# A change to a kernel

A Trainium2 kernel in Tile. Each change is traced through the code before it is run; then its result is given, and at the end why.

## The inputs

From the reference program:

~~~python
D_MODEL = 4096
BATCH = 1
SEQ = 256
DEPTH = 1
MIX_W = D_MODEL
HEAD_DIM = 128
ATTN_W = MIX_W // 2
CONV_W = MIX_W - ATTN_W
N_ATTN_HEADS = ATTN_W // HEAD_DIM
N_CONV_GROUPS = CONV_W // HEAD_DIM
BLOCK = 256
TOPK = 3
QCHUNK = 32
CONV_WIDTH = 3
NUM_BUCKETS = 32
MAX_DISTANCE = 128
EPS = 1e-6
PROJ_W = 4 * ATTN_W + 4 * CONV_W
kernel_name = "hymba_moba_shortconv_t5bias"
_drawn_inputs = setup_inputs
def setup_inputs(seed: int = 0) -> dict:
    key = jax.random.key(seed)
    ks = jax.random.split(key, 8)
    x = jax.random.normal(ks[0], (BATCH, SEQ, D_MODEL), jnp.float32)
    norm_gain = 1.0 + 0.02 * jax.random.normal(ks[1], (DEPTH, D_MODEL), jnp.float32)
    w_in = jax.random.normal(ks[2], (DEPTH, D_MODEL, PROJ_W), jnp.float32) * D_MODEL ** -0.5
    conv_w = jax.random.normal(ks[3], (DEPTH, CONV_WIDTH, CONV_W), jnp.float32) * CONV_WIDTH ** -0.5
    w_out = jax.random.normal(ks[4], (DEPTH, ATTN_W + CONV_W, D_MODEL), jnp.float32) * (ATTN_W + CONV_W) ** -0.5
    rel_bias = 0.5 * jax.random.normal(ks[5], (NUM_BUCKETS, N_ATTN_HEADS), jnp.float32)
    final_gain = 1.0 + 0.02 * jax.random.normal(ks[6], (D_MODEL,), jnp.float32)
    return {"x": x, "norm_gain": norm_gain, "w_in": w_in, "conv_w": conv_w,
            "w_out": w_out, "rel_bias": rel_bias, "final_gain": final_gain}
def setup_inputs(seed=0):
    import zlib
    import numpy as np
    out = dict(_drawn_inputs(seed))
    spreads = {}
    factors = {'norm_gain': 3.477, 'final_gain': 7.926, 'rel_bias': 5.913}
    for name, (base, spread) in spreads.items():
        noise = np.random.default_rng([zlib.crc32(name.encode()), seed]).standard_normal(out[name].shape)
        drawn = base * np.exp(spread * noise) if base else spread * noise
        out[name] = jnp.asarray(drawn.astype(out[name].dtype))
    for name, factor in factors.items():
        out[name] = (out[name] * factor).astype(out[name].dtype)
    return out
~~~

## The kernel

This version passes the check below.

~~~python
from contextlib import ExitStack
import numpy as np
import concourse.bass as bass
import concourse.tile as tile
from concourse import mybir
from concourse._compat import with_exitstack
from concourse.masks import make_identity
F32 = mybir.dt.float32
F32R = mybir.dt.float32r
BF16 = mybir.dt.bfloat16
AF = mybir.ActivationFunctionType
ALU = mybir.AluOpType
AX = mybir.AxisListType
P = 128
S = 256
D = 4096
KT = D // P
NQ = KT // 2
H = 16
HG = 4
NDP = 4
EPS = 1e-6
SCALE = 128 ** -0.5
MASKED = -1e30
B = 512
QUAD = 4 * B
WARM = 12
AHEAD = 2
RING = 3
SLOT = 4
LO = 4
HI = 2
AHEAD_HI = 8
LEAD = 2
KEPT = 13
BUCKETS = 32
COPIES = 32
EDGES = [16, 19, 21, 24, 27, 31, 35, 40, 46, 52, 59, 67, 77, 87, 99, 113]
SEVEN = frozenset((0, 2, 3, 5, 7, 8, 10, 12))
FIRST = (1, 3, 5, 7, 0, 9, 2, 11, 4, 8, 6, 10, 13, 12, 14, 15)
USUAL = (0, 1, 2, 3, 4, 5, 6, 7, 8, 9, 10, 11, 12, 13, 14, 15)
N_PAIRS = 16
PAIRS = [x for g in range(4) for x in (((0, 1), g), ((2, 3), g))]
PAIRS += [x for g in range(4) for x in (((4, 6), g), ((7, 5), g))]
ORDERS = [FIRST] + [USUAL] * (N_PAIRS - 1) + [FIRST] + [USUAL] * (NDP - 1)
SEVENS = [SEVEN] * (N_PAIRS + NDP)
SEVENS[0] = SEVENS[N_PAIRS] = SEVEN - {0, 2, 3, 5, 7}
SEVENS[1] = SEVEN - {0, 2, 3, 5}
SEVENS[N_PAIRS + 1] = SEVEN - {0, 2}
RAISE = {(1, 3): 7, (1, 5): 0, (1, 7): 2, (1, 9): 3, (1, 11): 5,
         (N_PAIRS, 6): 3, (N_PAIRS, 8): 5, (N_PAIRS, 11): 7, (N_PAIRS + 1, 5): 0, (N_PAIRS + 1, 7): 2}
M_AT = {(15, 3): 1, (15, 5): 3, (15, 7): 5, (15, 8): 7, (15, 9): 0, (15, 10): 9, (15, 11): 2,
        (15, 13): 11, (15, 14): 4, (15, 15): 8, (16, 0): 6, (16, 2): 10, (16, 3): 13, (16, 5): 12,
        (16, 7): 14, (16, 9): 15}
@with_exitstack
def hymba_layer(ctx: ExitStack, tc: tile.TileContext, xT, xres, gain, w, convw, wout,
                relb, onehot, fgain, out):
    nc = tc.nc
    PSUM = bass.MemoryType.PSUM
    ps_ = ctx.enter_context(tc.tile_pool(name="ps", bufs=1, space=PSUM))
    dram = ctx.enter_context(tc.tile_pool(name="dram", bufs=1, space=bass.MemoryType.DRAM))
    const = ctx.enter_context(tc.tile_pool(name="const", bufs=1, side="left"))
    g_sb = const.tile([P, KT], F32, name="g_sb")
    ident = const.tile([P, P], F32, name="ident")
    make_identity(nc, ident)
    rT = const.tile([P, 2], F32, name="rT")
    rQ = const.tile([P, 2], F32, name="rQ")
    cw = const.tile([P, 16, 3], F32, name="cw")
    sx = const.tile([P, 2, NDP], F32, name="sx")
    ss = const.tile([P, 2, 2 * NDP], F32, name="ss")
    const.tile([P, 8], F32, name="pad")
    bias_d = dram.tile([H, COPIES, 384], F32, name="bias_d")
    m_d = dram.tile([NQ, P, 4 * P], F32, name="m_d")
    kt = ctx.enter_context(tc.tile_pool(name="kt", bufs=1, side="left"))
    wp = ctx.enter_context(tc.tile_pool(name="wp", bufs=1, side="left"))
    ep = ctx.enter_context(tc.tile_pool(name="ep", bufs=1, side="left"))
    right = ExitStack()
    pool = right.enter_context(tc.tile_pool(name="attn", bufs=1, side="right"))
    cur = {"pool": pool}
    def bank(n):
        return ps_.tile([P, 512], F32, name=f"p{n}")
    zero = pool.tile([P, 512], BF16, name="zero", tag="qk", bufs=2)
    nc.vector.memset(zero, 0.0)
    warm = bank(1)
    for _ in range(WARM):
        nc.tensor.matmul(warm, zero[:, :P], zero, start=True, stop=True)
    spare = const.tile([P, 2], F32, name="spare")
    nc.scalar.copy(spare, zero[:, :2])
    A = {}
    def operands(q):
        A[q] = kt.tile([P, 7 if q in SEVEN else 4, 2, P], F32R, name=f"k{q}")
        return A[q]
    def sums_of(c):
        for dst, a, b, op in ((4, 0, 2, ALU.subtract), (5, 4, 1, ALU.subtract),
                              (6, 3, 5, ALU.add), (0, 1, 0, ALU.subtract)):
            nc.vector.tensor_tensor(c[:, dst], c[:, a], c[:, b], op)
    def parts(dst, c):
        nc.scalar.copy(dst[:, :, 0], c)
        nc.vector.tensor_tensor(dst[:, :, 1], c, dst[:, :, 0].bitcast(F32), ALU.subtract)
    def x_load(q):
        xr = pool.tile([P, 2, S], F32, name="xr", tag="pt", bufs=4)
        nc.sync.dma_start(xr, xT[q].rearrange("p (k t) -> p k t", k=2))
        return xr
    def x_scaled(q, xr):
        c = ep.tile([P, 8, P], F32, name="c", bufs=2)
        for j in range(2):
            nc.scalar.activation(c[:, 2 * j:2 * j + 2], xr[:, j].rearrange("p (a b) -> p a b", a=2),
                                 AF.Copy, scale=g_sb[:, 2 * q + j:2 * q + j + 1])
        return c
    def x_parts(q, xr):
        dst = operands(q)
        if q in SEVENS[0]:
            c = x_scaled(q, xr)
            sums_of(c)
            parts(dst, c[:, :7])
            return
        for j in range(2):
            d, xk = dst[:, 2 * j:2 * j + 2], xr[:, j].rearrange("p (a b) -> p a b", a=2)
            g = g_sb[:, 2 * q + j:2 * q + j + 1]
            nc.scalar.activation(d[:, :, 0], xk, AF.Copy, scale=g)
            nc.vector.scalar_tensor_tensor(d[:, :, 1], xk, g, d[:, :, 0].bitcast(F32),
                                           op0=ALU.mult, op1=ALU.subtract)
    def m_load(q):
        c = ep.tile([P, 8, P], F32, name="c", bufs=2)
        nc.sync.dma_start(c[:, :4], m_d[q].rearrange("p (a b) -> p a b", a=4))
        return c
    def m_parts(q, c):
        dst = operands(q)
        if q in SEVENS[N_PAIRS]:
            sums_of(c)
            parts(dst, c[:, :7])
        else:
            parts(dst[:, :4], c[:, :4])
    def made_up(q, c):
        sums_of(c)
        parts(A[q][:, 4:7], c[:, 4:7])
        parts(A[q][:, :1], c[:, :1])
    def squares(n):
        p, t = divmod(n, 2)
        xq = pool.tile([P, 2, B], F32, name="xq", tag="qk"[t]).rearrange("p n c -> p (n c)")
        nc.sync.dma_start(xq, xres[p][:, t * 2 * B:(t + 1) * 2 * B])
        nc.scalar.activation(xq, xq, AF.Square, accum_out=sx[:, t, p:p + 1])
    def rsqrt(dst, ps, n):
        v = const.tile([P, n], F32, name="rs_v", tag=f"rs_v{n}")
        s = const.tile([P, n], F32, name="rs_s", tag=f"rs_s{n}")
        nc.vector.tensor_scalar(v, ps, 1.0 / D, EPS, op0=ALU.mult, op1=ALU.add)
        nc.scalar.activation(s, v, AF.Sqrt)
        nc.vector.reciprocal(dst, s)
        nc.vector.tensor_tensor(s, dst, dst, ALU.mult)
        nc.vector.tensor_tensor(s, s, v, ALU.mult)
        nc.vector.tensor_scalar(s, s, -0.5, 1.5, op0=ALU.mult, op1=ALU.add)
        nc.vector.tensor_tensor(dst, dst, s, ALU.mult)
    def token_scale():
        s2 = const.tile([P, 2], F32, name="s2x")
        nc.vector.tensor_reduce(s2, sx, axis=AX.X, op=ALU.add)
        rsqrt(rT, s2, 2)
        nc.vector.tensor_scalar(rQ, rT, SCALE, None, op0=ALU.mult)
    def r_(t):
        return rT[:, t:t + 1]
    def bias_rows():
        tab = pool.tile([BUCKETS + 1, H], F32, name="tab", tag="lg", bufs=2)
        nc.vector.memset(tab, MASKED)
        nc.sync.dma_start(tab[:BUCKETS], relb)
        oh = pool.tile([BUCKETS + 1, 384], F32, name="oh", tag="bt", bufs=2)
        nc.sync.dma_start(oh, onehot)
        ps = bank(5)
        nc.tensor.matmul(ps[:H, :384], tab, oh, start=True, stop=True)
        row = pool.tile([H, 384], F32, name="row", tag="lg", bufs=2)
        nc.vector.tensor_copy(row, ps[:H, :384])
        return row
    def bias_store(row):
        nc.sync.dma_start(bias_d, row[:, None, :].to_broadcast([H, COPIES, 384]))
    V, Z, Q, K, QK, SM, PT, AM, BT, MT = [{} for _ in range(10)]
    def bias_load(h):
        if h >= H:
            return
        bt = BT[h] = pool.tile([P, 384], F32, name="bt", bufs=2)
        base = bias_d.offset + h * COPIES * 384
        for a in range(0, P, COPIES):
            for c0, c1, at in ((0, S, P - 1), (S, 384, S - 1)):
                nc.sync.dma_start(bt[a:a + COPIES, c0:c1],
                                  bass.AP(tensor=bias_d.tensor, offset=base + at - a,
                                          ap=[[383, COPIES], [1, c1 - c0]]))
    def turn(h, n):
        g, c = h // HG, (h % HG) * P
        ps = bank(n)
        for i, src in enumerate((Q, K)):
            for t in range(2):
                nc.tensor.transpose(ps[:, i * S + t * P:i * S + (t + 1) * P], src[g][:, t, c:c + P], ident)
        QK[h] = pool.tile([P, 512], F32, name="qk", bufs=2)
        nc.scalar.copy(QK[h], ps)
    def scores(h, n):
        qk, bt = QK.pop(h), BT.pop(h)
        ps = bank(n)
        nc.tensor.matmul(ps[:, :S], qk[:, P:S], qk[:, S:], start=True, stop=True)
        nc.tensor.matmul(ps[:, S:384], qk[:, :P], qk[:, S:384], start=True, stop=True)
        lg = pool.tile([P, 384], F32, name="lg", bufs=2)
        nc.vector.tensor_tensor(lg, ps[:, :384], bt, ALU.add)
        bias_load(h + 2)
        st = pool.tile([P, 6], F32, name="st", bufs=5)
        for i, (a, b) in enumerate(((0, S), (S, 384))):
            nc.vector.tensor_reduce(st[:, i:i + 1], lg[:, a:b], axis=AX.X, op=ALU.max, negate=True)
            nc.scalar.activation(lg[:, a:b], lg[:, a:b], AF.Exp, bias=st[:, i:i + 1],
                                 accum_out=st[:, 2 + i:3 + i])
        nc.vector.reciprocal(st[:, 4:6], st[:, 2:4])
        SM[h] = lg, st
    def probs(h, n):
        ps = bank(n)
        lg, st = SM[h]
        for j in range(3):
            nc.tensor.transpose(ps[:, j * P:(j + 1) * P], lg[:, j * P:(j + 1) * P], ident)
        PT[h] = pool.tile([P, 2 * S], F32, name="pt", bufs=4)[:, :384]
        nc.scalar.copy(PT[h], ps[:, :384])
    def values(h, n):
        g, c = h // HG, (h % HG) * P
        v, pt = V[g][:, :, c:c + P], PT.pop(h)
        st = SM.pop(h)[1]
        ps = bank(n)
        nc.tensor.matmul(ps[:, :P], pt[:, S:], v[:, 0], start=True, stop=True)
        nc.tensor.matmul(ps[:, P:S], pt[:, :P], v[:, 0], start=True, stop=False)
        nc.tensor.matmul(ps[:, P:S], pt[:, P:S], v[:, 1], start=False, stop=True)
        AM[h] = pool.tile([P, 2, P], F32, name="am", bufs=2)
        for t in range(2):
            nc.vector.scalar_tensor_tensor(AM[h][:, t], ps[:, t * P:(t + 1) * P], st[:, 5 - t:6 - t],
                                           Z[g][:, t, c:c + P], op0=ALU.mult, op1=ALU.mult)
    def m_tile(k):
        if k % 2 == 0:
            if k < H:
                t = ep.tile([P, 8, P], F32, name="c", bufs=2)[:, :4].rearrange("p (k a) c -> p k (a c)", k=2)
            else:
                t = cur["pool"].tile([P, 2, S], F32, name="mt", bufs=2)
            MT[k // 2] = t
        return MT[k // 2][:, k % 2]
    def m_store(k):
        if k % 2:
            nc.sync.dma_start(m_d[k // 2], MT.pop(k // 2).rearrange("p k t -> p (k t)"))
    def mixed(h, n):
        am = AM.pop(h)
        ps = bank(n)
        for t in range(2):
            nc.tensor.transpose(ps[:, t * P:(t + 1) * P], am[:, t], ident)
        nc.scalar.copy(m_tile(h), ps[:, :S])
        m_store(h)
    cv = {}
    right2 = ExitStack()
    def open_conv():
        right.close()
        cur["pool"] = right2.enter_context(tc.tile_pool(name="conv", bufs=1, side="right"))
        nc.sync.dma_start(cw, convw)
    def conv(k, n):
        j = (k % 4) * P
        s, b = cv["s"][:, :, j:j + P], cv["b"][:, :, j:j + P]
        ps = bank(n)
        for t in range(2):
            nc.tensor.transpose(ps[:, t * P:(t + 1) * P], s[:, t], ident)
        for t in range(2):
            nc.tensor.transpose(ps[:, S + t * P:S + (t + 1) * P], b[:, t], ident)
        y = cur["pool"].tile([P, S], F32, name="y", bufs=2)
        nc.scalar.activation(y, ps[:, :S], AF.Copy, scale=cw[:, k, 2:3])
        for i in (1, 2):
            nc.vector.scalar_tensor_tensor(y[:, i:], ps[:, :S - i], cw[:, k, 2 - i:3 - i], y[:, i:],
                                           op0=ALU.mult, op1=ALU.add)
        nc.vector.tensor_tensor(m_tile(16 + k), ps[:, S:], y, ALU.mult)
        m_store(16 + k)
    ENDS = ((3, 1, 1, "v"), (2, 1, 0, "e"), (4, 0, 0, "u"), (8, 0, 1, "w"))
    def early(acc):
        e, v, u, w_ = (ep.tile([P, B], F32, name=f"e{i}") for i in range(4))
        nc.scalar.copy(e, acc[1])
        nc.vector.tensor_tensor(v, acc[6], e, ALU.add)
        nc.vector.tensor_tensor(u, acc[7], v, ALU.add)
        nc.vector.tensor_tensor(v, acc[5], v, ALU.subtract)
        nc.vector.tensor_tensor(w_, acc[5], u, ALU.subtract)
        return {"e": e, "v": v, "u": u, "w": w_}
    def scaled(es, rows):
        for _, t, n, name in ENDS:
            nc.scalar.activation(es[name], es[name], AF.Copy, scale=rows[n][:, t:t + 1])
    def scaled(e, r):
        nc.scalar.activation(e, e, AF.Copy, scale=r)
    def two_done(dsts, rows):
        acc, es = cur["acc"], cur["es"]
        for b_, t, n, name in ENDS:
            nc.vector.scalar_tensor_tensor(dsts[n][:, t], acc[b_], rows[n][:, t:t + 1], es[name],
                                           op0=ALU.mult, op1=ALU.add)
    def qk_end(g):
        Q[g], K[g] = (pool.tile([P, 2, B], F32, name=x) for x in "qk")
        two_done((Q[g], K[g]), (rQ, rT))
    def vz_end(g):
        V[g], Z[g] = (pool.tile([P, 2, B], F32, name=x, tag=y) for x, y in ("vq", "zk"))
        two_done((V[g], Z[g]), (rT, rT))
        nc.scalar.activation(Z[g], Z[g], AF.Silu)
    def hc_end(g):
        if g == 0:
            open_conv()
        h, s = cur["pool"].tile([P, 2, B], F32, name="ch", tag="hz"), cur["pool"].tile([P, 2, B], F32, name="s")
        cv["s"] = s
        two_done((h, s), (rT, rT))
        nc.vector.tensor_tensor(s, s, h, ALU.mult)
    def zb_end(g):
        z, b = cur["pool"].tile([P, 2, B], F32, name="cz", tag="hz"), cur["pool"].tile([P, 2, B], F32, name="b")
        cv["b"] = b
        two_done((z, b), (rT, rT))
        nc.scalar.activation(z, z, AF.Silu)
        nc.vector.tensor_tensor(b, b, z, ALU.mult)
    fin = {}
    def open_out():
        right2.close()
        fin["pool"] = ctx.enter_context(tc.tile_pool(name="fin", bufs=1, side="right"))
        fin["hg"] = fin["pool"].tile([P, 2, D], F32, name="hg")
        out_load(0)
    def out_load(p):
        nc.sync.dma_start(fin["hg"][:, :, 2 * p * B:2 * (p + 1) * B], xres[p].rearrange("p (t f) -> p t f", t=2))
    def gain_load(p):
        gf = fin["gf"] = ep.tile([P, 8, P], F32, name="c", bufs=2).rearrange("p n c -> p (n c)")
        nc.sync.dma_start(gf, bass.AP(tensor=fgain.tensor, offset=fgain.offset + p * 2 * B,
                                      ap=[[0, P], [1, 2 * B]]))
    def row_of(p, t, n):
        c = 2 * p + n
        return fin["hg"][:, t, c * B:(c + 1) * B]
    def out_early(p, acc):
        v, u = (ep.tile([P, B], F32, name=f"e{i}") for i in range(2))
        x11, x12, x21, x22 = row_of(p, 1, 0), row_of(p, 1, 1), row_of(p, 0, 0), row_of(p, 0, 1)
        nc.scalar.copy(v, acc[1])
        nc.vector.tensor_tensor(x11, x11, v, ALU.add)
        nc.vector.tensor_tensor(v, acc[6], v, ALU.add)
        nc.vector.tensor_tensor(u, acc[7], v, ALU.add)
        nc.vector.tensor_tensor(v, acc[5], v, ALU.subtract)
        nc.vector.tensor_tensor(x12, x12, v, ALU.add)
        nc.vector.tensor_tensor(x21, x21, u, ALU.add)
        nc.vector.tensor_tensor(u, acc[5], u, ALU.subtract)
        nc.vector.tensor_tensor(x22, x22, u, ALU.add)
        gain_load(p)
    def out_end(p, ts=(1, 0), accs=(2, 3, 4, 8)):
        for b_, t, n, _ in ENDS:
            if t not in ts or b_ not in accs:
                continue
            hh = row_of(p, t, n)
            nc.vector.tensor_tensor(hh, cur["acc"][b_], hh, ALU.add)
            sq = ep.tile([P, B], F32, name=f"e{2 + n}")
            nc.scalar.activation(sq, hh, AF.Square, accum_out=ss[:, t, 2 * p + n:2 * p + n + 1])
            nc.vector.tensor_tensor(hh, hh, fin["gf"][:, n * B:(n + 1) * B], ALU.mult)
    def finish(t):
        s2 = const.tile([P, 1], F32, name="s2", bufs=2)
        nc.vector.tensor_reduce(s2, ss[:, t], axis=AX.X, op=ALU.add)
        rf = const.tile([P, 1], F32, name="rf", bufs=2)
        rsqrt(rf, s2, 1)
        for n, (a, b) in enumerate(((0, 512), (512, 1024), (1024, 2048), (2048, 3072), (3072, 4096))):
            row = fin["hg"][:, t, a:b]
            if n == 2:
                nc.scalar.activation(row, row, AF.Copy, scale=rf)
            else:
                nc.vector.tensor_scalar(row, row, rf, None, op0=ALU.mult)
            nc.sync.dma_start(out[t * P:(t + 1) * P, a:b], row)
    quads = [(p, i, q) for p, order in enumerate(ORDERS) for i, q in enumerate(order)]
    raws, xrs, halves, sums, kept_at = {}, {}, {}, {}, []
    def load(n):
        if n >= len(quads):
            return
        p, i, q = quads[n]
        raw = raws[n] = wp.tile([P, QUAD], F32, name="raw", bufs=AHEAD + 1)
        src = w[n] if n < w.shape[0] else wout[n - w.shape[0]]
        if p == 0:
            if i == 0:
                nc.scalar.dma_start(g_sb, gain)
                xr = xrs[q] = pool.tile([P, 2, S], F32, name="xr", tag="pt", bufs=4)
                for j, engine in enumerate((nc.sync, nc.scalar)):
                    engine.dma_start(xr[:, j], xT[q][:, j * S:(j + 1) * S])
            else:
                xrs[q] = x_load(q)
        if n < LEAD:
            for j in range(4):
                nc.sync.dma_start(raw[:, j * B:(j + 1) * B], src[:, j * B:(j + 1) * B])
        else:
            nc.sync.dma_start(raw, src)
    def units_of(n):
        p, i, q = quads[n]
        if q in SEVENS[p]:
            return [(n, "raw", 1, (((1, 1),), ((6, 3),), ((3, 2),))),
                    (n, "sum", 0, (((4, 5),), ((0, 7),))),
                    (n, "sum", 2, (((5, 6),), ((2, 4),)))]
        a, b = (((1, 3), (0, 8)), ((1, 2), (0, 4))), (((3, 3), (2, 8)), ((3, 2), (2, 4)))
        if n < LEAD or p == N_PAIRS + NDP - 1 and i >= KEPT:
            return [(n, "raw", 0, a), (n, "raw", 2, b)]
        return [(n, "raw", 0, a + b)]
    units = [u for n in range(len(quads)) for u in units_of(n)]
    def split(u):
        n, kind, at, products = units[u]
        first = u == 0 or units[u - 1][0] != n
        p, i, q = quads[n]
        if first:
            load(n + AHEAD)
            if p == 0:
                x_parts(q, xrs.pop(q))
            if q in SEVENS[p]:
                raw = raws[n].rearrange("p (b c) -> p b c", b=4)
                t = sums[n] = wp.tile([P, 4, B], F32, name="sum")
                nc.vector.tensor_tensor(t[:, :2], raw[:, 1:3], raw[:, :1].to_broadcast([P, 2, B]), ALU.add)
                nc.vector.tensor_tensor(t[:, 2], t[:, 0], raw[:, 2], ALU.add)
                nc.vector.tensor_tensor(t[:, 3], t[:, 2], raw[:, 3], ALU.add)
        src = raws[n] if kind == "raw" else sums[n].rearrange("p b c -> p (b c)")
        m = len(products) * B
        src = src[:, at * B:at * B + m]
        if p == N_PAIRS + NDP - 1 and i >= KEPT:
            spot = USUAL[2 * len(kept_at):]
            kept_at.append(u)
            hi, lo = (kt.tile([P, 7 if k in SEVEN else 4, 2, P], F32R, name=f"k{k}")
                      .rearrange("p n h c -> p (n h c)") for k in spot[:2])
        else:
            hi = wp.tile([P, SLOT * B], F32R, name="hi", bufs=RING)
            lo = wp.tile([P, SLOT * B], F32R, name="lo", bufs=RING)
        step = B if n < LEAD else m if m < 4 * B else LO * B
        for a in range(0, m, step):
            half = step if step < 2 * HI * B else HI * B
            for b in range(a, a + step, half):
                nc.scalar.copy(hi[:, b:b + half], src[:, b:b + half])
            c = slice(a, a + step)
            nc.vector.tensor_tensor(lo[:, c], src[:, c], hi[:, c].bitcast(F32), ALU.subtract)
        halves[u] = hi, lo
    def tasks_of(p):
        t = {}
        def put(at, f, *a):
            t.setdefault(at, []).append((f, a))
        if p < 8 and p % 2:
            for j, (at, banks) in enumerate(zip(((4, 7, 14), (6, 10, 17), (9, 13, 20), (12, 16, 23)),
                                                ((1, 7, 5), (6, 1, 6), (5, 7, 7), (6, 1, 5)))):
                for f, a_, n in zip((turn, scores, probs), at, banks):
                    put(a_, f, p // 2 * HG + j, n)
        elif 2 <= p <= 8:
            for j, (at, banks) in enumerate(zip(((4, 8), (8, 12), (12, 16), (16, 20)),
                                                ((1, 7), (6, 5), (1, 7), (6, 5)))):
                for f, a_, n in zip((values, mixed), at, banks):
                    put(a_, f, (p - 2) // 2 * HG + j, n)
        elif p == N_PAIRS + 1:
            put(8, nc.scalar.activation, spare[:, :1], ss[:, 0, :1], AF.Sqrt)
        elif p in (10, 12, 14):
            for j in range(4):
                put(4 + 5 * j, conv, (p - 10) // 2 * 4 + j, (1, 6, 7, 5)[j])
        return t
    ENDERS = ([x for g in range(4) for x in ((qk_end, g), (vz_end, g))]
              + [x for g in range(4) for x in ((hc_end, g), (zb_end, g))])
    m_order = list(M_AT.values())
    m_raw = {}
    acc = {}
    for n in range(AHEAD):
        load(n)
    split(0)
    split(1)
    last_seven = [max(i for i, q in enumerate(o) if q in SEVENS[p]) for p, o in enumerate(ORDERS)]
    plan = {}
    for u, (n, kind, at, products) in enumerate(units):
        for pr in products:
            for a_, b_ in pr:
                plan.setdefault((quads[n][0], b_), []).append((u, a_))
    first_of = {pb: x[0] for pb, x in plan.items()}
    last_of = {pb: x[-1] for pb, x in plan.items()}
    def block(u, hi, lo, b0, a_, b_, what="hl"):
        p, i, q = quads[units[u][0]]
        h_, l_ = hi[:, b0 * B:(b0 + 1) * B], lo[:, b0 * B:(b0 + 1) * B]
        s0, s1 = first_of[p, b_] == (u, a_), last_of[p, b_] == (u, a_)
        if s0 and "h" in what:
            acc[b_] = bank(b_)
        a, b = A[q][:, a_, 0], A[q][:, a_, 1]
        if "h" in what:
            nc.tensor.matmul(acc[b_], a, h_, start=s0, stop=False)
            nc.tensor.matmul(acc[b_], b, h_, start=False, stop=False)
        if "l" in what:
            nc.tensor.matmul(acc[b_], a, l_, start=False, stop=s1)
    behind, tasks, kept, raised = None, {}, [], {}
    for u, (n, kind, at, products) in enumerate(units):
        p, i, q = quads[n]
        if u + 2 < len(units):
            split(u + 2)
        start_of_quad = u == 0 or units[u - 1][0] != n
        end_of_quad = u + 1 == len(units) or units[u + 1][0] != n
        if start_of_quad and i == 0:
            behind, tasks = None, {}
            if p == N_PAIRS:
                behind = 0
                tasks = {5 + 5 * j: [(conv, (12 + j, (1, 6, 7, 5)[j]))] for j in range(4)}
                tasks[22] = [(open_out, ())]
            elif p > N_PAIRS:
                out_load(p - N_PAIRS)
        hi, lo = halves.pop(u)
        late = u in kept_at
        if late:
            kept.append((u, hi, lo, products))
        todo = [(b0, a_, b_) for b0, pr in enumerate(products) for a_, b_ in pr
                if not (late and b_ in (3, 2))]
        g = AHEAD_HI if len(products) > 2 and not late else 1
        for j0 in range(0, len(todo), g):
            for x in todo[j0:j0 + g] if g > 1 else ():
                block(u, hi, lo, *x, what="h")
            for x in todo[j0:j0 + g]:
                block(u, hi, lo, *x, what="l" if g > 1 else "hl")
                if behind is not None:
                    behind += 1
                    for f, args in tasks.pop(behind, []):
                        f(*args)
        if not end_of_quad:
            continue
        if p == 0:
            if 4 <= i < 4 + 2 * NDP:
                squares(i - 4)
            if i == 0:
                row = bias_rows()
            if i == 12:
                token_scale()
        if p == 1 and i in (0, 4, 5):
            if i:
                bias_load(i - 4)
            else:
                bias_store(row)
        if i == last_seven[p]:
            assert not tasks
            behind, tasks = 0, tasks_of(p)
            if p < N_PAIRS:
                es = cur["es"] = early(acc)
                rows = (rQ if p < 8 and p % 2 == 0 else rT, rT)
                for j, (_, t, c, name) in enumerate(ENDS):
                    tasks.setdefault(5 + 3 * j, []).append((scaled, (es[name], rows[c][:, t:t + 1])))
            else:
                out_early(p - N_PAIRS, acc)
        if (p, i) in M_AT:
            if not m_raw:
                m_raw[M_AT[p, i]] = m_load(M_AT[p, i])
            at = m_order.pop(0)
            assert at == M_AT[p, i]
            m_parts(at, m_raw.pop(at))
            if m_order:
                m_raw[m_order[0]] = m_load(m_order[0])
        if (p, i + 1) in RAISE:
            q = RAISE[p, i + 1]
            raised[q] = x_load(q) if p < N_PAIRS else m_load(q)
        if (p, i) in RAISE:
            q = RAISE[p, i]
            made_up(q, x_scaled(q, raised.pop(q)) if p < N_PAIRS else raised.pop(q))
        if i == NQ - 1:
            assert not tasks, (p, tasks)
            cur["acc"] = dict(acc)
            if p < N_PAIRS:
                ENDERS[p][0](ENDERS[p][1])
            elif p < N_PAIRS + NDP - 1:
                out_end(p - N_PAIRS)
    out_end(NDP - 1, (0,))
    finish(0)
    for acc_ in (3, 2):
        for u, hi, lo, products in kept:
            for b0, pr in enumerate(products):
                for a_, b_ in pr:
                    if b_ == acc_:
                        block(u, hi, lo, b0, a_, b_)
        out_end(NDP - 1, (1,), (acc_,))
    finish(1)
_OUTS = [((S, D), "float32")]
def _layout(x, norm_gain, w_in, conv_w, w_out, rel_bias, final_gain):
    def blocks(src, order, c1, c2):
        b1, b2 = src[:, :, c1:c1 + B], src[:, :, c2:c2 + B]
        return [np.concatenate((b2[2 * q], b1[2 * q], b2[2 * q + 1], b1[2 * q + 1]), axis=1) for q in order]
    w = w_in[0].reshape(KT, P, 4 * 4096)
    w_quads = []
    for p, ((c1, c2), g) in enumerate(PAIRS):
        w_quads += blocks(w, ORDERS[p], c1 * 2048 + g * B, c2 * 2048 + g * B)
    w_quads = np.stack(w_quads)
    wo = w_out[0].reshape(KT, P, D)
    wo_quads = []
    for p in range(NDP):
        wo_quads += blocks(wo, ORDERS[N_PAIRS + p], 2 * p * B, (2 * p + 1) * B)
    wo_quads = np.stack(wo_quads)
    dist = 255 - np.arange(384)
    bucket = np.where(dist < 0, BUCKETS,
                      np.where(dist < 16, dist, 15 + np.searchsorted(EDGES, dist, side="right")))
    onehot = (bucket[None, :] == np.arange(BUCKETS + 1)[:, None]).astype(np.float32)
    return {
        "xT": x[0].T.reshape(NQ, 2, P, S).transpose(0, 2, 1, 3).reshape(NQ, P, 2 * S),
        "xres": x[0].reshape(2, P, NDP, 2 * B).transpose(2, 1, 0, 3).reshape(NDP, P, 4 * B),
        "gain": norm_gain[0].reshape(KT, P).T,
        "w": w_quads,
        "convw": conv_w[0].reshape(3, 16, P).transpose(2, 1, 0),
        "wout": wo_quads,
        "relb": rel_bias,
        "onehot": onehot,
        "fgain": final_gain,
    }
def kernel(**inputs):
    import concourse.bacc as _bacc
    from concourse.bass_utils import run_bass_kernel_spmd as _run
    laid = _layout(**{k: np.asarray(v) for k, v in inputs.items()})
    nc = _bacc.Bacc("TRN2", target_bir_lowering=False, num_devices=1,
                    dynamic_dma_scratch_size=1024)
    arrays, args = {}, []
    for name, a in laid.items():
        a = np.ascontiguousarray(a)
        arrays[f"in_{name}_dram"] = a
        args.append(nc.dram_tensor(f"in_{name}_dram", a.shape, mybir.dt.from_np(a.dtype),
                                   kind="ExternalInput").ap())
    for i, (shape, dtype) in enumerate(_OUTS):
        dt = mybir.dt.from_np(np.dtype(dtype))
        args.append(nc.dram_tensor(f"out_{i}_dram", shape, dt, kind="ExternalOutput").ap())
    with tile.TileContext(nc) as tc:
        hymba_layer(tc, *args)
    r = _run(nc, [arrays], core_ids=[0])
    return r.results[0]["out_0_dram"][None]
~~~

## The check

Each version is built for the chip and then run in the instruction-level simulator with its race detector on. The run must end, and the outputs must be finite and agree with the reference within bounds. A version can fail by a data race, a semaphore race, a deadlock, NaN or inf, wrong values, a read of memory that it has not written, or a refusal by the build. The simulator fills memory that was never written with NaN and refuses most reads of bytes that still belong to an earlier tile. Tile gives a tile its slot at its first write; tiles of one tag take their slots in the order in which the code first writes them, while other ready work may be reordered; a deadlock over slots is found when the kernel is built. The race detector takes semaphore waits and drains, with what follows from them, as order. Queue order serves between TensorE's matmuls and transposes, except in the row-tile case below; on another engine it does not order a compute instruction's write after an earlier compute instruction's read, whatever the distance. It also counts as data races, when nothing orders them, two engines on one PSUM bank and 32-partition quadrant, reads included; two matmuls from different row tiles of one tiling mode into one bank and quadrant; and two Pool instructions in which different Q7 cores both read or both write the same 16 partitions, the cores being counted from each operand's start partition. A wait on an engine's compute instruction covers its earlier compute instructions. Most reads of SBUF or PSUM bytes last written under another tensor's name are refused, padding included.

## Change 1, to the kernel above

~~~diff
--- before.py
+++ after.py
@@ -24,31 +24,49 @@
 MASKED = -1e30
 B = 512
 QUAD = 4 * B
-WARM = 12
+WARM = 10
+PRE_FROM = 2
+T1S = 4
+T1_AT = 30
 AHEAD = 2
+PATS = {"7": "PSPSPSPSPSPSPSPP", "8": "PSPSSPSPSSPSPSPP", "n": "PSPSPSPSSPSPSPSP",
+        "9": "PSSPSSPSPSSPSSPP", "m": "PSSPSPSSPSPSSPSP",  "e": "PSPSPSPSPSPSSPPP"}
+KIND = "01999999" "9m9m9m9m" "077e"
 RING = 3
 SLOT = 4
 LO = 4
 HI = 2
+OUT_AT = (12, 18, 20, 26, 30, 40)
+TS = (5, 7, 9, 11)
 AHEAD_HI = 8
 LEAD = 2
 KEPT = 13
 BUCKETS = 32
 COPIES = 32
 EDGES = [16, 19, 21, 24, 27, 31, 35, 40, 46, 52, 59, 67, 77, 87, 99, 113]
-SEVEN = frozenset((0, 2, 3, 5, 7, 8, 10, 12))
-FIRST = (1, 3, 5, 7, 0, 9, 2, 11, 4, 8, 6, 10, 13, 12, 14, 15)
-USUAL = (0, 1, 2, 3, 4, 5, 6, 7, 8, 9, 10, 11, 12, 13, 14, 15)
+SEVEN = (0, 2, 4, 6, 8, 10, 12, 14, 11)
+EIGHT = (1, 3, 5, 7, 9, 13, 15)
+FIRST0 = (1, 3, 5, 7, 0, 9, 2, 8, 4, 10, 6, 12, 11, 14, 13, 15)
+FIRST = (1, 3, 5, 7, 0, 9, 2, 8, 4, 10, 6, 12, 11, 14, 13, 15)
+SECOND = (0, 1, 2, 4, 3, 6, 5, 8, 7, 10, 9, 12, 11, 14, 13, 15)
+SWAP = {1: 2, 2: 1, 3: 5, 5: 3, 4: 6, 6: 4, 7: 8, 8: 7}
 N_PAIRS = 16
 PAIRS = [x for g in range(4) for x in (((0, 1), g), ((2, 3), g))]
 PAIRS += [x for g in range(4) for x in (((4, 6), g), ((7, 5), g))]
-ORDERS = [FIRST] + [USUAL] * (N_PAIRS - 1) + [FIRST] + [USUAL] * (NDP - 1)
-SEVENS = [SEVEN] * (N_PAIRS + NDP)
-SEVENS[0] = SEVENS[N_PAIRS] = SEVEN - {0, 2, 3, 5, 7}
-SEVENS[1] = SEVEN - {0, 2, 3, 5}
-SEVENS[N_PAIRS + 1] = SEVEN - {0, 2}
-RAISE = {(1, 3): 7, (1, 5): 0, (1, 7): 2, (1, 9): 3, (1, 11): 5,
-         (N_PAIRS, 6): 3, (N_PAIRS, 8): 5, (N_PAIRS, 11): 7, (N_PAIRS + 1, 5): 0, (N_PAIRS + 1, 7): 2}
+def in_order(pattern, seven, eight):
+    a, b = iter(seven), iter(eight)
+    return tuple(next(a) if x == "S" else next(b) for x in pattern)
+def of(pattern):
+    n = pattern.count("S")
+    return in_order(pattern, SEVEN[:n], EIGHT + SEVEN[n:]), set(SEVEN[:n])
+ORDERS, SEVENS = zip(*([(FIRST0, {8, 10, 12, 14}), (SECOND, {4, 6, 8, 10, 12, 14})]
+                       + [of(PATS[k]) for k in KIND[2:N_PAIRS]]
+                       + [(FIRST, {8, 10, 12, 14})] + [of(PATS[k]) for k in KIND[N_PAIRS + 1:]]))
+BOTH = {q for q in range(NQ) for a, b in ((0, N_PAIRS), (N_PAIRS, N_PAIRS + NDP)) for p in range(a, b)
+        if q in SEVENS[p] and any(q not in SEVENS[x] for x in range(p, b))}
+SIZES = [8 if q in BOTH else 7 if any(q in x for x in SEVENS) else 4 for q in range(NQ)]
+RAISE = {(1, 1): 4, (1, 3): 6, (1, 11): 0, (1, 12): 2, (1, 13): 11,
+         (N_PAIRS, 6): 0, (N_PAIRS, 8): 2, (N_PAIRS, 10): 4, (N_PAIRS, 12): 6}
 M_AT = {(15, 3): 1, (15, 5): 3, (15, 7): 5, (15, 8): 7, (15, 9): 0, (15, 10): 9, (15, 11): 2,
         (15, 13): 11, (15, 14): 4, (15, 15): 8, (16, 0): 6, (16, 2): 10, (16, 3): 13, (16, 5): 12,
         (16, 7): 14, (16, 9): 15}
@@ -67,7 +85,7 @@
     rQ = const.tile([P, 2], F32, name="rQ")
     cw = const.tile([P, 16, 3], F32, name="cw")
     sx = const.tile([P, 2, NDP], F32, name="sx")
-    ss = const.tile([P, 2, 2 * NDP], F32, name="ss")
+    ss = const.tile([P, 2, NDP + 1], F32, name="ss")
     const.tile([P, 8], F32, name="pad")
     bias_d = dram.tile([H, COPIES, 384], F32, name="bias_d")
     m_d = dram.tile([NQ, P, 4 * P], F32, name="m_d")
@@ -76,9 +94,9 @@
     ep = ctx.enter_context(tc.tile_pool(name="ep", bufs=1, side="left"))
     right = ExitStack()
     pool = right.enter_context(tc.tile_pool(name="attn", bufs=1, side="right"))
-    cur = {"pool": pool}
+    cur = {"pool": pool, "p": 0}
     def bank(n):
-        return ps_.tile([P, 512], F32, name=f"p{n}")
+        return ps_.tile([P, 512], F32, name=f"p{SWAP[n] if cur['p'] % 2 else n}")
     zero = pool.tile([P, 512], BF16, name="zero", tag="qk", bufs=2)
     nc.vector.memset(zero, 0.0)
     warm = bank(1)
@@ -87,12 +105,14 @@
     spare = const.tile([P, 2], F32, name="spare")
     nc.scalar.copy(spare, zero[:, :2])
     A = {}
+    def g_at(q):
+        return 7 if q in BOTH else 0
     def operands(q):
-        A[q] = kt.tile([P, 7 if q in SEVEN else 4, 2, P], F32R, name=f"k{q}")
+        A[q] = kt.tile([P, SIZES[q], 2, P], F32R, name=f"k{q}")
         return A[q]
-    def sums_of(c):
-        for dst, a, b, op in ((4, 0, 2, ALU.subtract), (5, 4, 1, ALU.subtract),
-                              (6, 3, 5, ALU.add), (0, 1, 0, ALU.subtract)):
+    def sums_of(q, c):
+        for dst, a, b, op in ((4, 0, 2, ALU.add), (5, 4, 1, ALU.subtract),
+                              (6, 3, 5, ALU.subtract), (g_at(q), 0, 1, ALU.subtract)):
             nc.vector.tensor_tensor(c[:, dst], c[:, a], c[:, b], op)
     def parts(dst, c):
         nc.scalar.copy(dst[:, :, 0], c)
@@ -111,8 +131,8 @@
         dst = operands(q)
         if q in SEVENS[0]:
             c = x_scaled(q, xr)
-            sums_of(c)
-            parts(dst, c[:, :7])
+            sums_of(q, c)
+            parts(dst, c[:, :SIZES[q]])
             return
         for j in range(2):
             d, xk = dst[:, 2 * j:2 * j + 2], xr[:, j].rearrange("p (a b) -> p a b", a=2)
@@ -127,14 +147,14 @@
     def m_parts(q, c):
         dst = operands(q)
         if q in SEVENS[N_PAIRS]:
-            sums_of(c)
-            parts(dst, c[:, :7])
+            sums_of(q, c)
+            parts(dst, c[:, :SIZES[q]])
         else:
             parts(dst[:, :4], c[:, :4])
     def made_up(q, c):
-        sums_of(c)
+        sums_of(q, c)
         parts(A[q][:, 4:7], c[:, 4:7])
-        parts(A[q][:, :1], c[:, :1])
+        parts(A[q][:, g_at(q):g_at(q) + 1], c[:, g_at(q):g_at(q) + 1])
     def squares(n):
         p, t = divmod(n, 2)
         xq = pool.tile([P, 2, B], F32, name="xq", tag="qk"[t]).rearrange("p n c -> p (n c)")
@@ -146,8 +166,9 @@
         nc.vector.tensor_scalar(v, ps, 1.0 / D, EPS, op0=ALU.mult, op1=ALU.add)
         nc.scalar.activation(s, v, AF.Sqrt)
         nc.vector.reciprocal(dst, s)
-        nc.vector.tensor_tensor(s, dst, dst, ALU.mult)
-        nc.vector.tensor_tensor(s, s, v, ALU.mult)
+        for i in range(n):
+            nc.vector.scalar_tensor_tensor(s[:, i:i + 1], dst[:, i:i + 1], v[:, i:i + 1], dst[:, i:i + 1],
+                                           op0=ALU.mult, op1=ALU.mult)
         nc.vector.tensor_scalar(s, s, -0.5, 1.5, op0=ALU.mult, op1=ALU.add)
         nc.vector.tensor_tensor(dst, dst, s, ALU.mult)
     def token_scale():
@@ -255,31 +276,27 @@
             nc.tensor.transpose(ps[:, t * P:(t + 1) * P], s[:, t], ident)
         for t in range(2):
             nc.tensor.transpose(ps[:, S + t * P:S + (t + 1) * P], b[:, t], ident)
-        y = cur["pool"].tile([P, S], F32, name="y", bufs=2)
+        y = cur["pool"].tile([P, S], F32, name="y", bufs=4)
         nc.scalar.activation(y, ps[:, :S], AF.Copy, scale=cw[:, k, 2:3])
         for i in (1, 2):
             nc.vector.scalar_tensor_tensor(y[:, i:], ps[:, :S - i], cw[:, k, 2 - i:3 - i], y[:, i:],
                                            op0=ALU.mult, op1=ALU.add)
         nc.vector.tensor_tensor(m_tile(16 + k), ps[:, S:], y, ALU.mult)
         m_store(16 + k)
-    ENDS = ((3, 1, 1, "v"), (2, 1, 0, "e"), (4, 0, 0, "u"), (8, 0, 1, "w"))
+    ENDS = ((3, 1, 1), (2, 1, 0), (4, 0, 0), (8, 0, 1))
     def early(acc):
-        e, v, u, w_ = (ep.tile([P, B], F32, name=f"e{i}") for i in range(4))
-        nc.scalar.copy(e, acc[1])
-        nc.vector.tensor_tensor(v, acc[6], e, ALU.add)
-        nc.vector.tensor_tensor(u, acc[7], v, ALU.add)
-        nc.vector.tensor_tensor(v, acc[5], v, ALU.subtract)
-        nc.vector.tensor_tensor(w_, acc[5], u, ALU.subtract)
-        return {"e": e, "v": v, "u": u, "w": w_}
-    def scaled(es, rows):
-        for _, t, n, name in ENDS:
-            nc.scalar.activation(es[name], es[name], AF.Copy, scale=rows[n][:, t:t + 1])
+        es = cur["es"] = ep.tile([P, 4, B], F32, name="es")
+        nc.scalar.copy(es[:, 0], acc[1])
+        nc.vector.tensor_tensor(es[:, 1], acc[6], es[:, 0], ALU.add)
+        nc.vector.tensor_tensor(es[:, 2], acc[7], es[:, 1], ALU.add)
+        nc.vector.tensor_tensor(es[:, 1::2], acc[5][:, None, :].to_broadcast([P, 2, B]), es[:, 1:3], ALU.subtract)
+    def part(t, n):
+        return cur["es"][:, 2 * (1 - t) + n]
     def scaled(e, r):
         nc.scalar.activation(e, e, AF.Copy, scale=r)
     def two_done(dsts, rows):
-        acc, es = cur["acc"], cur["es"]
-        for b_, t, n, name in ENDS:
-            nc.vector.scalar_tensor_tensor(dsts[n][:, t], acc[b_], rows[n][:, t:t + 1], es[name],
+        for b_, t, n in ENDS:
+            nc.vector.scalar_tensor_tensor(dsts[n][:, t], cur["acc"][b_], rows[n][:, t:t + 1], part(t, n),
                                            op0=ALU.mult, op1=ALU.add)
     def qk_end(g):
         Q[g], K[g] = (pool.tile([P, 2, B], F32, name=x) for x in "qk")
@@ -313,31 +330,31 @@
         gf = fin["gf"] = ep.tile([P, 8, P], F32, name="c", bufs=2).rearrange("p n c -> p (n c)")
         nc.sync.dma_start(gf, bass.AP(tensor=fgain.tensor, offset=fgain.offset + p * 2 * B,
                                       ap=[[0, P], [1, 2 * B]]))
-    def row_of(p, t, n):
-        c = 2 * p + n
-        return fin["hg"][:, t, c * B:(c + 1) * B]
+    def row_of(p, t):
+        return fin["hg"][:, t, 2 * p * B:2 * (p + 1) * B]
+    def pair_of(t):
+        return cur["es"][:, 2 * (1 - t):2 * (2 - t)].rearrange("p n c -> p (n c)")
     def out_early(p, acc):
-        v, u = (ep.tile([P, B], F32, name=f"e{i}") for i in range(2))
-        x11, x12, x21, x22 = row_of(p, 1, 0), row_of(p, 1, 1), row_of(p, 0, 0), row_of(p, 0, 1)
-        nc.scalar.copy(v, acc[1])
-        nc.vector.tensor_tensor(x11, x11, v, ALU.add)
-        nc.vector.tensor_tensor(v, acc[6], v, ALU.add)
-        nc.vector.tensor_tensor(u, acc[7], v, ALU.add)
-        nc.vector.tensor_tensor(v, acc[5], v, ALU.subtract)
-        nc.vector.tensor_tensor(x12, x12, v, ALU.add)
-        nc.vector.tensor_tensor(x21, x21, u, ALU.add)
-        nc.vector.tensor_tensor(u, acc[5], u, ALU.subtract)
-        nc.vector.tensor_tensor(x22, x22, u, ALU.add)
+        early(acc)
+        if p == NDP - 1:
+            for t in (0, 1):
+                added(p, t)
         gain_load(p)
-    def out_end(p, ts=(1, 0), accs=(2, 3, 4, 8)):
-        for b_, t, n, _ in ENDS:
-            if t not in ts or b_ not in accs:
-                continue
-            hh = row_of(p, t, n)
-            nc.vector.tensor_tensor(hh, cur["acc"][b_], hh, ALU.add)
-            sq = ep.tile([P, B], F32, name=f"e{2 + n}")
-            nc.scalar.activation(sq, hh, AF.Square, accum_out=ss[:, t, 2 * p + n:2 * p + n + 1])
-            nc.vector.tensor_tensor(hh, hh, fin["gf"][:, n * B:(n + 1) * B], ALU.mult)
+    def out_end(p):
+        for b_, t, n in ENDS:
+            nc.vector.tensor_tensor(part(t, n), cur["acc"][b_], part(t, n), ALU.add)
+    def added(p, t):
+        nc.vector.tensor_tensor(row_of(p, t), row_of(p, t), pair_of(t), ALU.add)
+    def squared(p, t):
+        nc.scalar.activation(pair_of(t), row_of(p, t), AF.Square, accum_out=ss[:, t, p:p + 1])
+    def gained(p, t):
+        nc.vector.tensor_tensor(row_of(p, t), row_of(p, t), fin["gf"], ALU.mult)
+    def last_end(t, accs):
+        for b_, t_, n in ENDS:
+            if t_ == t and b_ in accs:
+                row = row_of(NDP - 1, t)[:, n * B:(n + 1) * B]
+                nc.vector.tensor_tensor(row, cur["acc"][b_], row, ALU.add)
+                nc.scalar.activation(part(t, n), row, AF.Square, accum_out=ss[:, t, NDP - 1 + n:NDP + n])
     def finish(t):
         s2 = const.tile([P, 1], F32, name="s2", bufs=2)
         nc.vector.tensor_reduce(s2, ss[:, t], axis=AX.X, op=ALU.add)
@@ -347,36 +364,53 @@
             row = fin["hg"][:, t, a:b]
             if n == 2:
                 nc.scalar.activation(row, row, AF.Copy, scale=rf)
+            elif n == 4:
+                nc.vector.scalar_tensor_tensor(row, row, rf, fin["gf"], op0=ALU.mult, op1=ALU.mult)
             else:
                 nc.vector.tensor_scalar(row, row, rf, None, op0=ALU.mult)
             nc.sync.dma_start(out[t * P:(t + 1) * P, a:b], row)
     quads = [(p, i, q) for p, order in enumerate(ORDERS) for i, q in enumerate(order)]
     raws, xrs, halves, sums, kept_at = {}, {}, {}, {}, []
+    PRE = [n for n, (p, i, q) in enumerate(quads) if q in SEVENS[p] and p >= PRE_FROM]
+    t1_d = dram.tile([T1S, P, B], F32, name="t1_d")
+    t1s, t1_next = {}, [0]
+    def source(n):
+        return w[n] if n < w.shape[0] else wout[n - w.shape[0]]
+    def first_sum(n):
+        t1 = t1s[n] = t1_d[PRE.index(n) % T1S]
+        nc.sync.dma_start(t1, source(n)[:, :B])
+        nc.gpsimd.dma_start(t1, source(n)[:, B:2 * B], accum_op=ALU.add)
     def load(n):
         if n >= len(quads):
             return
         p, i, q = quads[n]
         raw = raws[n] = wp.tile([P, QUAD], F32, name="raw", bufs=AHEAD + 1)
-        src = w[n] if n < w.shape[0] else wout[n - w.shape[0]]
+        src = source(n)
         if p == 0:
             if i == 0:
                 nc.scalar.dma_start(g_sb, gain)
                 xr = xrs[q] = pool.tile([P, 2, S], F32, name="xr", tag="pt", bufs=4)
-                for j, engine in enumerate((nc.sync, nc.scalar)):
-                    engine.dma_start(xr[:, j], xT[q][:, j * S:(j + 1) * S])
+                nc.scalar.dma_start(xr[:, 1], xT[q][:, S:])
             else:
                 xrs[q] = x_load(q)
         if n < LEAD:
             for j in range(4):
                 nc.sync.dma_start(raw[:, j * B:(j + 1) * B], src[:, j * B:(j + 1) * B])
+                if n == 0 and j == 0:
+                    nc.sync.dma_start(xrs[q][:, 0], xT[q][:, :S])
+        elif n in PRE:
+            nc.sync.dma_start(raw[:, :B], t1s.pop(n))
+            nc.sync.dma_start(raw[:, B:], src[:, B:])
         else:
             nc.sync.dma_start(raw, src)
+        if n >= T1_AT and len(t1s) < T1S - 1 and t1_next[0] < len(PRE):
+            first_sum(PRE[t1_next[0]])
+            t1_next[0] += 1
     def units_of(n):
         p, i, q = quads[n]
         if q in SEVENS[p]:
-            return [(n, "raw", 1, (((1, 1),), ((6, 3),), ((3, 2),))),
-                    (n, "sum", 0, (((4, 5),), ((0, 7),))),
-                    (n, "sum", 2, (((5, 6),), ((2, 4),)))]
+            return [(n, "raw", 0, (((4, 5),), ((1, 1),), ((6, 3),), ((3, 2),))),
+                    (n, "sum", 0, (((5, 6),), ((g_at(q), 7),), ((2, 4),)))]
         a, b = (((1, 3), (0, 8)), ((1, 2), (0, 4))), (((3, 3), (2, 8)), ((3, 2), (2, 4)))
         if n < LEAD or p == N_PAIRS + NDP - 1 and i >= KEPT:
             return [(n, "raw", 0, a), (n, "raw", 2, b)]
@@ -392,17 +426,19 @@
                 x_parts(q, xrs.pop(q))
             if q in SEVENS[p]:
                 raw = raws[n].rearrange("p (b c) -> p b c", b=4)
-                t = sums[n] = wp.tile([P, 4, B], F32, name="sum")
-                nc.vector.tensor_tensor(t[:, :2], raw[:, 1:3], raw[:, :1].to_broadcast([P, 2, B]), ALU.add)
-                nc.vector.tensor_tensor(t[:, 2], t[:, 0], raw[:, 2], ALU.add)
-                nc.vector.tensor_tensor(t[:, 3], t[:, 2], raw[:, 3], ALU.add)
+                k = sum(x in SEVENS[p] for x in ORDERS[p][:i])
+                t = sums[n] = (cur["pool"] if k % 2 and p < N_PAIRS else wp).tile([P, 3, B], F32, name="sum")
+                if n not in PRE:
+                    nc.vector.tensor_tensor(raw[:, 0], raw[:, 0], raw[:, 1], ALU.add)
+                nc.vector.tensor_tensor(t[:, 0], raw[:, 0], raw[:, 2], ALU.subtract)
+                nc.vector.tensor_tensor(t[:, 1:], raw[:, 1::2], t[:, :1].to_broadcast([P, 2, B]), ALU.subtract)
         src = raws[n] if kind == "raw" else sums[n].rearrange("p b c -> p (b c)")
         m = len(products) * B
         src = src[:, at * B:at * B + m]
         if p == N_PAIRS + NDP - 1 and i >= KEPT:
-            spot = USUAL[2 * len(kept_at):]
+            spot = ORDERS[p][2 * len(kept_at):]
             kept_at.append(u)
-            hi, lo = (kt.tile([P, 7 if k in SEVEN else 4, 2, P], F32R, name=f"k{k}")
+            hi, lo = (kt.tile([P, SIZES[k], 2, P], F32R, name=f"k{k}")
                       .rearrange("p n h c -> p (n h c)") for k in spot[:2])
         else:
             hi = wp.tile([P, SLOT * B], F32R, name="hi", bufs=RING)
@@ -420,21 +456,35 @@
         def put(at, f, *a):
             t.setdefault(at, []).append((f, a))
         if p < 8 and p % 2:
-            for j, (at, banks) in enumerate(zip(((4, 7, 14), (6, 10, 17), (9, 13, 20), (12, 16, 23)),
-                                                ((1, 7, 5), (6, 1, 6), (5, 7, 7), (6, 1, 5)))):
-                for f, a_, n in zip((turn, scores, probs), at, banks):
-                    put(a_, f, p // 2 * HG + j, n)
+            for at, f, j, n in ((4, turn, 0, 1), (5, turn, 1, 6), (6, scores, 0, 7), (8, scores, 1, 5),
+                                (9, turn, 2, 1), (11, probs, 0, 6), (12, turn, 3, 7), (13, scores, 2, 5),
+                                (14, probs, 1, 1), (15, scores, 3, 6)):
+                put(at, f, p // 2 * HG + j, n)
         elif 2 <= p <= 8:
-            for j, (at, banks) in enumerate(zip(((4, 8), (8, 12), (12, 16), (16, 20)),
-                                                ((1, 7), (6, 5), (1, 7), (6, 5)))):
+            for j, (at, banks) in enumerate(zip(((4, 8), (6, 10), (8, 12), (11, 14)),
+                                                ((1, 7), (6, 1), (5, 5), (7, 6)))):
                 for f, a_, n in zip((values, mixed), at, banks):
                     put(a_, f, (p - 2) // 2 * HG + j, n)
         elif p == N_PAIRS + 1:
-            put(8, nc.scalar.activation, spare[:, :1], ss[:, 0, :1], AF.Sqrt)
+            put(8, root_table)
         elif p in (10, 12, 14):
             for j in range(4):
-                put(4 + 5 * j, conv, (p - 10) // 2 * 4 + j, (1, 6, 7, 5)[j])
+                put(4 + 3 * j, conv, (p - 10) // 2 * 4 + j, (7, 5, 1, 6)[j])
         return t
+    def heads_of(p):
+        if p <= 8 and p % 2 == 0 and p:
+            return {6: [(probs, (p // 2 * HG - 2, 1))], 7: [(probs, (p // 2 * HG - 1, 6))]}
+        if p == N_PAIRS:
+            t = {6 + 5 * j: [(conv, (12 + j, (1, 6, 7, 5)[j]))] for j in range(4)}
+            t[23] = [(open_out, ())]
+            return t
+        if p > N_PAIRS:
+            return {OUT_AT[j]: [(f, (p - N_PAIRS - 1, t))] for j, (f, t) in
+                    enumerate((f, t) for f in (added, squared, gained) for t in (1, 0))}
+        return {}
+    def root_table():
+        nc.scalar.activation(spare[:, :1], cur["es"][:, 0, :1], AF.Square)
+        nc.scalar.activation(spare[:, 1:], spare[:, :1], AF.Sqrt)
     ENDERS = ([x for g in range(4) for x in ((qk_end, g), (vz_end, g))]
               + [x for g in range(4) for x in ((hc_end, g), (zb_end, g))])
     m_order = list(M_AT.values())
@@ -467,17 +517,15 @@
     behind, tasks, kept, raised = None, {}, [], {}
     for u, (n, kind, at, products) in enumerate(units):
         p, i, q = quads[n]
-        if u + 2 < len(units):
-            split(u + 2)
+        cur["p"] = p
         start_of_quad = u == 0 or units[u - 1][0] != n
         end_of_quad = u + 1 == len(units) or units[u + 1][0] != n
+        early_now = end_of_quad and i == last_seven[p]
+        if u + 2 < len(units) and not early_now:
+            split(u + 2)
         if start_of_quad and i == 0:
-            behind, tasks = None, {}
-            if p == N_PAIRS:
-                behind = 0
-                tasks = {5 + 5 * j: [(conv, (12 + j, (1, 6, 7, 5)[j]))] for j in range(4)}
-                tasks[22] = [(open_out, ())]
-            elif p > N_PAIRS:
+            behind, tasks = 0, heads_of(p)
+            if p > N_PAIRS:
                 out_load(p - N_PAIRS)
         hi, lo = halves.pop(u)
         late = u in kept_at
@@ -513,12 +561,13 @@
             assert not tasks
             behind, tasks = 0, tasks_of(p)
             if p < N_PAIRS:
-                es = cur["es"] = early(acc)
+                early(acc)
                 rows = (rQ if p < 8 and p % 2 == 0 else rT, rT)
-                for j, (_, t, c, name) in enumerate(ENDS):
-                    tasks.setdefault(5 + 3 * j, []).append((scaled, (es[name], rows[c][:, t:t + 1])))
+                for j, (_, t, c) in enumerate(ENDS):
+                    tasks.setdefault(TS[j] if i < NQ - 2 else 4 + j, []).append((scaled, (part(t, c), rows[c][:, t:t + 1])))
             else:
                 out_early(p - N_PAIRS, acc)
+            split(u + 2)
         if (p, i) in M_AT:
             if not m_raw:
                 m_raw[M_AT[p, i]] = m_load(M_AT[p, i])
@@ -540,7 +589,7 @@
                 ENDERS[p][0](ENDERS[p][1])
             elif p < N_PAIRS + NDP - 1:
                 out_end(p - N_PAIRS)
-    out_end(NDP - 1, (0,))
+    last_end(0, (4, 8))
     finish(0)
     for acc_ in (3, 2):
         for u, hi, lo, products in kept:
@@ -548,7 +597,7 @@
                 for a_, b_ in pr:
                     if b_ == acc_:
                         block(u, hi, lo, b0, a_, b_)
-        out_end(NDP - 1, (1,), (acc_,))
+        last_end(1, (acc_,))
     finish(1)
 _OUTS = [((S, D), "float32")]
 def _layout(x, norm_gain, w_in, conv_w, w_out, rel_bias, final_gain):
~~~

### Trace

1. Hunks in order.
 - Constants: WARM 12 to 10; new T1S, T1_AT, PATS, KIND, OUT_AT, TS. SEVEN, EIGHT, ORDERS, SEVENS, SWAP, BOTH, SIZES and RAISE are new or rebuilt; M_AT stays as printed context.
 - `ss` becomes [P,2,5]; `bank` swaps PSUM names on odd pairs; `operands` sizes k tiles by SIZES.
 - `sums_of` and `made_up` use `g_at(q)`; the changed `parts` calls in `x_parts` and `m_parts` use `SIZES[q]`.
 - `rsqrt` fuses two multiplies; `y` gets 4 slots; e0..e3 become one `es`; output ends split into added/squared/gained/last_end.
 - `first_sum` adds two weight blocks in DRAM `t1_d` with an accumulating Pool DMA; `load` reads it.
 - `units_of` and `split` use new products and a 3-block `sum`, in wp or the right-hand pool.
 - Task tables move; `heads_of` runs at the start of a pair; `split(u + 2)` moves after `early` on the last seven-quad.

2. Is the new seven-product algebra right? c4=c0+c2, c5=c4-c1, c6=c3-c5, g=c0-c1. Weights: s=r0+r1, t0=s-r2, t1=r1-t0=r2-r0, t2=r3-t0. Early gives es0=P1, es1=P5-P6-P1, es2=P7+P6+P1, es3=P5-es2.
 - t1,n1: c6·r2 + (c0+c2)r2 + c1r0 - c1r2 = c3r2 + c1r0.
 - t0,n0: c2·t2 + c0r1 + c2(r0+r1-r2) = c0r1 + c2r3.
 - t0,n1: P5-es2 = c0r0 + c2r2. t1,n0: c3r3 + c1r1.
 All four match the plain products. The write `es[:, 1::2]` reads blocks 1 and 2 and writes 1 and 3, so block 2 is never overwritten before its read.

3. Pattern counts. "9" is PSSPSSPSPSSPSSPP: 9 S, 7 P. "m" is PSSPSPSSPSPSSPSP: 9 S, 7 P. "7" and "e": 7 S, 9 P, with eight = 1,3,5,7,9,13,15,14,11. KIND has 8+8+4=20 letters. In the first half the seven sets only grow. In the second half pair 16 has 14 as seven and pair 17 has it plain, so BOTH={14}. SIZES: eight tiles of 7, one of 8, seven of 4, a total of 92 KiB.

4. Does it fit? kt 94208. wp: raw 24576, sum 6144, hi and lo 49152, giving 79872. ep: c 8192 and es 8192, giving 16384. attn: qk 4096, pt 8192, lg 3072, bt 3072, tags q and k 8192 (V and Z use tags "q" and "k" by unpacking), st 160, am 2048, sum 6144, giving 34976. const about 1344. The total is 226784. Against 224 KiB less the kernel's 1024-byte scratch, 228352, it fits. conv: hz, s and b 12288, y 4096, mt 4096, sum 6144, giving 26624. fin: 32768. Both are below attn.

5. Is `t1_d` ready before `load` pops it? PRE starts at n=33 (pair 2, i=1). load(30), load(31) and load(32) make sums 33, 34 and 36. load(33) pops one and makes another. At most 3 are outstanding over 4 slots, and the longest run of S is 2. The accumulating DMA is issued from GpSimd, which the Trainium skill's DMA page requires for accumulate. The plain write, accumulate and read name one DRAM tile, so Tile's tracked dependencies put semaphore waits between them.

6. Do task lists drain before the assertions? With "9", last_seven is 13 and two plain quads give 16 blocks; the largest key is 15. With "m", last_seven is 14 and 8 blocks follow; the ends sit at 4..7 and odd pairs from 9 have no other tasks. Heads at 6 and 7, open_out at 23 and OUT_AT up to 40 fall inside the early part of a pair. These close.

7. Raises in pair 1. SECOND is 0,1,2,4,3,6,5,8,7,10,9,12,11,14,13,15. Tile 4 is raised after i=1 and used as seven at i=3; 6 after i=3, used at i=5; 0 after i=11; 2 after i=12; 11 after i=13, its plain use being at i=12. Pair 16: 0, 2, 4 and 6 are used at i=4, 6, 8 and 10 and raised at 6, 8, 10 and 12. All are in time.

8. M_AT replaces x operands by m operands while pair 15 still runs. Is each q finished first? KIND[15] is "m", so with S = 0,2,4,6,8,10,12,14,11 the order of pair 15 is: i0:1, i1:0, i2:2, i3:3, i4:4, i5:5, i6:6, i7:8, i8:7, i9:10, i10:9, i11:12, i12:14, i13:13, i14:11, i15:15. `m_parts` runs after the blocks of its quad.
 - 1 at 3, 3 at 5, 5 at 7, 7 at 8 (used at 8), 0 at 9, 9 at 10 (used at 10), 2 at 11: fine.
 - `(15, 13): 11`: quad 11 is used at i=14, after the replacement. This is open.
 - 4 at 14, 8 at 15, and 6, 10, 13, 12, 14, 15 in pair 16: fine.

9. Follow (15, 13). `m_parts(11, c)` calls `operands(11)`, which sets `A[11]` to a new tile of tag k11, size 7. SEVENS[16] is {8,10,12,14}, so the else branch runs: `parts(dst[:, :4], c[:, :4])`. Blocks 4, 5 and 6 of the new tile are not written. RAISE has no later entry for 11.

10. Next quad (15, 14), q=11, is in SEVENS[15]. Its units are `((4, 5),), ((1, 1),), ((6, 3),), ((3, 2),)` and `((5, 6),), ((0, 7),), ((2, 4),)`. `block` reads `A[q][:, a_, 0]` with a_=4 first: bytes of the new k11 tile that only the previous k11 tile ever wrote. Blocks 6 and 5 are the same. Blocks 1, 3, 0 and 2 hold m values in place of x values, so the products would be wrong besides. In the old order quad 11 stood at i=11, before i=13, which is why this entry was safe there.

11. Could anything rescue it? `split` only prepares weights two units ahead; `block` looks up `A[q]` when the matmul is emitted, after the replacement. Slot reuse does not deadlock either: the old k11 tile's last reader is in pair 14, so the new tile gets its slot.

12. Weighing: space, algebra, DRAM sums and tasks close. The k11 read happens on every schedule, and comes before any output could be compared. The forecast is a refused read of bytes still belonging to the earlier k11 tile; wrong values would only rank behind it.

Verdict before the run: it reads memory that it has not written, or goes out of bounds (chance of passing: 3 in 100).

### Result

The version read memory that it had not written, or went out of bounds.

~~~text
RuntimeError: Attempt to read data for sbuf tensor k11_10457 (id: 1436) accessed memory that's potentially conflicting with
  - k11_642 (line 111, id: 107)
~~~

## Trying a fix

Steps 8 to 10 found this fault: the message's `k11_10457` is the m tile that `(15, 13): 11` installs too early, and `k11_642` is its x tile. With the order of pair 15 kept, a repair must install 11 after quad (15, 14), so it trades places with 4, already used.

~~~diff
--- before.py
+++ after.py
@@ -69,5 +69,5 @@
          (N_PAIRS, 6): 0, (N_PAIRS, 8): 2, (N_PAIRS, 10): 4, (N_PAIRS, 12): 6}
 M_AT = {(15, 3): 1, (15, 5): 3, (15, 7): 5, (15, 8): 7, (15, 9): 0, (15, 10): 9, (15, 11): 2,
-        (15, 13): 11, (15, 14): 4, (15, 15): 8, (16, 0): 6, (16, 2): 10, (16, 3): 13, (16, 5): 12,
+        (15, 13): 4, (15, 14): 11, (15, 15): 8, (16, 0): 6, (16, 2): 10, (16, 3): 13, (16, 5): 12,
         (16, 7): 14, (16, 9): 15}
 @with_exitstack
~~~

Quad 4 is last used at (15, 4) and next at (16, 8); quad 11 at (15, 14) and next at (16, 12). `m_parts` follows a quad's blocks, so both replacements fall between uses, and `m_order` follows the swapped values. Both m rows are stored by pair 14, and no space or tile count changes. The remaining risk is a second fault hidden in the last pairs, such as the output tasks or kept halves; passing seems more likely. Chance of passing: 80 in 100.

The patched version passed the check.

The run confirms the schedule swap and meets no second fault in the simulator; the patched version was not run on a chip. The patch cures the fault: `A[11]` keeps its x parts through their last use. No part of the change is given up; 11 is replaced one quad later and 4 one quad earlier. A pair-16 slot before 11's use at i=12 would also serve. The change's other hunks were not tested alone.

## Why change 1 failed

The rule comes from the stated check: most reads of bytes that still belong to an earlier tile are refused, and this matmul's read is one of them. An operand may be replaced only after its last use, and the new tile must hold every block that its next use reads. The passing kernel had 11 at i=11, before its entry in `M_AT`.

A chip would be harmed too (not run): by the code, blocks 0 to 3 hold m values where pair 15 needs x, so its products are wrong whatever blocks 4 to 6 hold.

The trace in hindsight. The forecast was right. Steps 8 to 10 decided it. Recounting holds: 9 S in "9" and "m", `BOTH`={14}, 92 KiB of k tiles, 226784 bytes, first entry of `PRE` 33, and the seven-product algebra.

Step 11 is too wide: "`split` only prepares weights two units ahead". With p == 0 it also calls `x_parts`, which sets `A[q]`. In pair 15 it does not, so the conclusion stands.

The second fault named, m values in blocks 0 to 3, is absent from the patched version, where 11 is replaced only after its blocks at (15, 14). That version's pass also settles, for the simulator, the doubts on space, `t1_d` order, task lists and raises, since it keeps those lines.

To carry over. When a change reorders the quads of a pair, check every entry of a schedule keyed by position that replaces an operand: it must fall after the last use of the old operand and before the first use of the new one, and the new tile must have every block that its next use reads.
